# A change to a kernel

A Trainium2 kernel in Tile for eight cores. Each change is traced through the code before it is run; then its result is given, and at the end why.

## The inputs

From the reference program:

~~~python
D_MODEL = 1024
BATCH = 1
SEQ = 2048
DEPTH = 1
CHUNK = 64
N_MIXERS = 4
HEAD_DIM = 64
MIX_WIDTH = D_MODEL
MEM_LEN = 256
X_HEADS = 4
X_WIDTH = X_HEADS * HEAD_DIM
BRANCH_WIDTH = MIX_WIDTH + X_WIDTH
SG_BLOCK = 128
SG_GROUPS = 8
SG_GROUP_CH = MIX_WIDTH // SG_GROUPS
SWA_WINDOW = 128
SWA_Q_HEADS = MIX_WIDTH // HEAD_DIM
SWA_KV_HEADS = 2
SWA_GROUP = SWA_Q_HEADS // SWA_KV_HEADS
WINDOW_CHUNKS = SWA_WINDOW // CHUNK
BAND = (WINDOW_CHUNKS + 1) * CHUNK
REL_BUCKETS = 32
REL_MAX_DIST = 128
CONV_WIDTH = 31
SHORT_CONV_WIDTH = 3
D_FF = -(-8 * D_MODEL // (3 * 256)) * 256
DEEPNORM_ALPHA = (2 * DEPTH) ** 0.25
DEEPNORM_BETA = (8 * DEPTH) ** -0.25
LN_EPS = 1e-5
NEG_INF = -1e30
N_PER_TYPE = tuple(len(range(m, DEPTH, N_MIXERS)) for m in range(N_MIXERS))
kernel_name = 'hybrid_chunk_causal_interleaved_trunk'
_first_inputs = setup_float32
_narrow_inputs = setup_float32
~~~

The reference program's inputs, by name, type and shape, before any split over the cores:

~~~text
x: bfloat16 [1, 2048, 1024]
mem: bfloat16 [1, 256, 1024]
a_w_in: bfloat16 [1, 1024, 2304]
a_v_ln_g: bfloat16 [1, 1024]
a_v_ln_b: bfloat16 [1, 1024]
a_w_s: bfloat16 [1, 8, 128, 128]
a_b_s: bfloat16 [1, 8, 128]
b_w_in: bfloat16 [0, 1024, 1536]
b_sinks: bfloat16 [0, 16]
rel_bias: bfloat16 [32, 16]
c_w_in: bfloat16 [0, 1024, 2304]
c_conv_w: bfloat16 [0, 31, 1024]
c_conv_b: bfloat16 [0, 1024]
c_ln_g: bfloat16 [0, 1024]
c_ln_b: bfloat16 [0, 1024]
d_w_in: bfloat16 [0, 1024, 3328]
d_conv_w: bfloat16 [0, 3, 1024]
w_mem_kv: bfloat16 [1, 1024, 512]
w_o: bfloat16 [1, 1280, 1024]
ln1_g: bfloat16 [1, 1024]
ln1_b: bfloat16 [1, 1024]
ffn_w_in: bfloat16 [1, 1024, 5632]
ffn_w_down: bfloat16 [1, 2816, 1024]
ln2_g: bfloat16 [1, 1024]
ln2_b: bfloat16 [1, 1024]
~~~

## The kernel

This version passes the check below. Lines that stand in the diff are not repeated here, as marked.

~~~python
import concourse.bass as bass
import concourse.tile as tile
from concourse import mybir
from concourse.libnrt import PhysicalAddress, logical_to_physical_core_id
from concourse.masks import make_identity
from concourse.replica_groups import get_dma_mask_from_physical
F32 = mybir.dt.float32
F32R = mybir.dt.float32r
BF16 = mybir.dt.bfloat16
AF = mybir.ActivationFunctionType
OP = mybir.AluOpType
AX = mybir.AxisListType
P = 128
ALPHA = 2.0 ** 0.25
EPS = 1e-5
GROUPS = [list(range(8))]
# ... lines 17 to 24 stand in the diff
        "mem": (None, "core_a", None),
        "w_mem_kv": (None, None, ("core_b", "hbm")),
    }
def kernel(tc, ins, outs):
    nc = tc.nc
    out = outs[0]
    x, mem = ins["x"], ins["mem"]
    w_in = ins["a_w_in"][0].rearrange("(k p) n -> p k n", p=P)
    w_kv = ins["w_mem_kv"][0].rearrange("(p k) n -> p k n", p=P)
    w_o = ins["w_o"][0].rearrange("(k p) n -> p k n", p=P)
    w_f = ins["ffn_w_in"][0].rearrange("(k p) n -> p k n", p=P)
    w_d = ins["ffn_w_down"][0].rearrange("(k p) n -> p k n", p=P)
    with (
# ... lines 38 to 52 stand in the diff
        nc.vector.memset(ones[:], 1.0)
        mhalf = cp.tile([P, 1], F32, name="mhalf")
# ... lines 55 to 64 stand in the diff
        ws_sb = ap.tile([P, 8, P], BF16, name="ws_sb")
        vgb = cp.tile([16, P], BF16, name="vgb")
# ... lines 67 to 78 stand in the diff
        win[6] = load_in(6)
        win[7] = load_in(7)
        nc.sync.dma_start(out=ws_sb[:], in_=ins["a_w_s"][0].rearrange("g i j -> i g j"))
# ... lines 82 to 89 stand in the diff
        wo = []
        for c in range(5):
            w = wslot(f"wo{c}")
            v = w[:].rearrange("p a b -> p (a b)").rearrange("p (a b) -> p a b", a=2)
            nc.sync.dma_start(out=v, in_=w_o[:, 2 * c:2 * c + 2, :])
            wo.append(v)
        load_bc("ln1_g")
        load_bc("ln1_b")
        wf = {}
        for c in range(11):
            for half in range(2):
                w = wslot(f"wf{c}_{half}")
                nc.sync.dma_start(out=w[:], in_=w_f[:, :, half * DFF + c * 256: half * DFF + (c + 1) * 256])
                wf[c, half] = w
        load_bc("ln2_g")
        load_bc("ln2_b")
        wd = []
        for c in range(11):
            w = wslot(f"wd{c}")
# ... lines 109 to 154 stand in the diff
        with tc.collective(replica_groups=GROUPS, shared_outs=[kvg[:]], sems=1) as cc:
# ... lines 156 to 369 stand in the diff
~~~

## The check

Each version is built for the chip and then run in the instruction-level simulator with its race detector on. The run must end, and the outputs must be finite and agree with the reference within bounds. A version can fail by a data race, a semaphore race, a deadlock, NaN or inf, wrong values, a read of memory that it has not written, or a refusal by the build. The simulator fills memory that was never written with NaN and refuses most reads of bytes that still belong to an earlier tile. Tile gives a tile its slot at its first write; tiles of one tag take their slots in the order in which the code first writes them, while other ready work may be reordered; a deadlock over slots is found when the kernel is built.

## Change 1, to the kernel above

~~~diff
--- before.py
+++ after.py
@@ -17,8 +17,8 @@
 KT = 8
 NF = 22
 DFF = 2816
-J0 = 4
-NWARM = 10
+J0 = 5
+NWARM = 7
 def input_shard_spec():
     return {
         "x": (None, ("core_a", "core_b", "hbm"), None),
@@ -38,15 +38,17 @@
         tc.tile_pool(name="const", bufs=1) as cp,
         tc.tile_pool(name="act", bufs=1) as ap,
         tc.tile_pool(name="tmp", bufs=2) as tp,
-        tc.tile_pool(name="wts", bufs=18) as wp,
+        tc.tile_pool(name="wts", bufs=14) as wp,
         tc.tile_pool(name="mm", bufs=4, space=bass.MemoryType.PSUM) as pp,
-        tc.tile_pool(name="acc", bufs=2, space=bass.MemoryType.PSUM) as pacc,
-        tc.manual_schedule(engines={mybir.EngineType.PE, mybir.EngineType.SP}),
+        tc.tile_pool(name="acc", bufs=4, space=bass.MemoryType.PSUM) as pacc,
+        tc.manual_schedule(),
     ):
         def wslot(name):
             return wp.tile([P, KT, 256], BF16, name=name, tag="w")
         def ps(shape, dt=F32, name="ps"):
             return pp.tile(shape, dt, name=name, tag="mm")
+        def pa(shape, dt=F32, name="pa"):
+            return pacc.tile(shape, dt, name=name, tag="acc")
         ident = cp.tile([P, P], BF16, name="ident")
         make_identity(nc, ident[:])
         ones = cp.tile([P, 512], BF16, name="ones")
@@ -55,10 +57,14 @@
         nc.vector.memset(mhalf[:], -0.5)
         eps = cp.tile([P, 1], F32, name="eps")
         nc.vector.memset(eps[:], EPS)
+        scr = cp.tile([P, 1], F32, name="scr")
+        def preload(func):
+            nc.scalar.activation(out=scr[:], in_=eps[:], func=func)
+        preload(AF.Gelu_apprx_tanh)
         def load_in(c):
             w = wslot(f"win{c}")
             nc.sync.dma_start(out=w[:], in_=w_in[:, :, c * 256:(c + 1) * 256])
-            return w
+            return lambda k: w[:, k, :]
         x_sb = [ap.tile([P, 1024], BF16, name=f"x{t}") for t in range(2)]
         mem_sb = ap.tile([P, 1024], BF16, name="mem_sb")
         wkv_sb = ap.tile([P, KT, P], BF16, name="wkv_sb")
@@ -67,12 +73,16 @@
         l1 = cp.tile([16, P], BF16, name="l1")
         bs_bc = cp.tile([P, 8, P], BF16, name="bs_bc")
         bc = {nm: cp.tile([P, 1024], BF16, name=nm + "_bc") for nm in ("ln1_g", "ln1_b", "ln2_g", "ln2_b")}
+        bp = {nm: cp.tile([P, 256], BF16, name=nm + "_bp") for nm in ("ln2_g", "ln2_b")}
         def load_bc(nm):
             nc.sync.dma_start(out=bc[nm][:], in_=ins[nm][0:1, :].to_broadcast([P, 1024]))
         win = {}
-        nc.sync.dma_start(out=x_sb[0][:], in_=x[0, 0:P, :])
-        win[4] = load_in(4)
-        nc.sync.dma_start(out=x_sb[1][:], in_=x[0, P:2 * P, :])
+        for t in range(2):
+            nc.sync.dma_start(out=x_sb[t][:], in_=x[0, t * P:(t + 1) * P, :])
+        w4 = [ap.tile([P, 4, 256], BF16, name=f"w4_{h}") for h in range(2)]
+        for h in range(2):
+            nc.sync.dma_start(out=w4[h][:], in_=w_in[:, 4 * h:4 * h + 4, 1024:1280])
+        win[4] = lambda k: w4[k // 4][:, k % 4, :]
         win[5] = load_in(5)
         nc.sync.dma_start(out=mem_sb[:], in_=mem[0])
         nc.sync.dma_start(out=wkv_sb[:], in_=w_kv)
@@ -82,8 +92,9 @@
         win[8] = load_in(8)
         nc.sync.dma_start(out=vgb[0:8, :], in_=ins["a_v_ln_g"][0].rearrange("(g c) -> g c", c=P))
         nc.sync.dma_start(out=vgb[8:16, :], in_=ins["a_v_ln_b"][0].rearrange("(g c) -> g c", c=P))
+        win[0] = load_in(0)
         nc.sync.dma_start(out=bs_bc[:], in_=ins["a_b_s"][:].rearrange("o g i -> o (g i)").to_broadcast([P, 1024]).rearrange("p (g i) -> p g i", g=8))
-        for c in range(4):
+        for c in range(1, 4):
             win[c] = load_in(c)
         nc.sync.dma_start(out=l1[0:8, :], in_=ins["ln1_g"][0].rearrange("(g c) -> g c", c=P))
         nc.sync.dma_start(out=l1[8:16, :], in_=ins["ln1_b"][0].rearrange("(g c) -> g c", c=P))
@@ -109,46 +120,61 @@
             v = w[:].rearrange("p a b -> p (a b)").rearrange("p (a b) -> p a b", a=2)
             nc.sync.dma_start(out=v, in_=w_d[:, 2 * c:2 * c + 2, :])
             wd.append(v)
+        for nm in ("ln2_g", "ln2_b"):
+            for i in range(4):
+                nc.sync.dma_start(out=bp[nm][32 * i:32 * i + 32, :], in_=ins[nm][0:1, 256 * i:256 * i + 256].to_broadcast([32, 256]))
         warm = ps([P, 512], name="warm")
         for _ in range(NWARM):
             nc.tensor.matmul(warm[:], ones[:, 0:P], ones[:], start=True, stop=True)
         def transpose_rows(src, dst, cols):
-            tps = ps([P, KT, P], BF16, name="tps")
-            for k in range(KT):
-                nc.tensor.transpose(tps[:, k, :], src[:, k, :], ident[:])
-            nc.vector.tensor_copy(dst[:, 0:4, cols], tps[:, 0:4, :])
-            nc.scalar.copy(dst[:, 4:8, cols], tps[:, 4:8, :])
-        def ln_stats(src, t, name):
-            st = tp.tile([P, 2, 6], F32, name="st", tag="st")
-            for hh in range(2):
-                nc.vector.bn_stats(out=st[:, hh, :], in_=src[:, hh * 512:(hh + 1) * 512])
-            return ln_finish(st)
-        def ln_finish(st):
-            mv = tp.tile([P, 2], F32, name="mv", tag="mv")
-            nc.vector.bn_aggr(out=mv[:], in_=st[:].rearrange("p a b -> p (a b)"))
+            for h in range(2):
+                tps = ps([P, 4, P], BF16, name="tps")
+                for k in range(4):
+                    nc.tensor.transpose(tps[:, k, :], src[:, 4 * h + k, :], ident[:])
+                if h == 0:
+                    nc.vector.tensor_copy(dst[h][:, :, cols], tps[:])
+                else:
+                    nc.scalar.copy(dst[h][:, :, cols], tps[:])
+        def pair_tile(shape, name):
+            return [ap.tile(shape, BF16, name=f"{name}{h}") for h in range(2)]
+        def rstd_pool(mv):
             ve = tp.tile([P, 1], F32, name="ve", tag="ve")
             nc.gpsimd.tensor_scalar(out=ve[:], in0=mv[:, 1:2], scalar1=EPS, scalar2=None, op0=OP.add)
             rs = tp.tile([P, 1], F32, name="rs", tag="rs")
             nc.gpsimd.tensor_tensor(out=rs[:], in0=ve[:], in1=mhalf[:], op=OP.pow)
-            return mv, rs
-        xT = ap.tile([P, KT, 256], BF16, name="xT")
+            return rs
+        def aggr(st):
+            mv = tp.tile([P, 2], F32, name="mv", tag="mv")
+            nc.vector.bn_aggr(out=mv[:], in_=st[:].rearrange("p a b -> p (a b)"))
+            return mv
+        xT = pair_tile([P, 4, 256], "xT")
         z = [ap.tile([P, 1024], F32, name=f"z{t}", tag=f"ze{t}") for t in range(2)]
-        def v_chunk(c, t):
-            w = win[4 + c]
-            pv = ps([P, 256], name="pv")
-            for k in range(KT):
-                nc.tensor.matmul(pv[:], xT[:, k, t * P:(t + 1) * P], w[:, k, :], start=(k == 0), stop=(k == KT - 1))
+        def xTs(k, s):
+            return xT[k // 4][:, k % 4, s]
+        def rows(t):
+            return slice(t * P, (t + 1) * P)
+        def v_mm(pv, c, t, ks):
+            for k in ks:
+                nc.tensor.matmul(pv[:], xTs(k, rows(t)), win[4 + c](k), start=(k == 0), stop=(k == KT - 1))
+        def v_gelu(pv, c, t):
             nc.scalar.activation(out=z[t][:, c * 256:(c + 1) * 256], in_=pv[:], func=AF.Gelu_apprx_tanh)
+        def v_chunk(c):
+            pvs = [pa([P, 256], name="pv") for _ in range(2)]
+            for ks in (range(0, 4), range(4, 8)) if c == 0 else (range(8),):
+                for t in range(2):
+                    v_mm(pvs[t], c, t, ks)
+            for t in range(2):
+                v_gelu(pvs[t], c, t)
         for t in range(2):
-            transpose_rows(x_sb[t][:].rearrange("p (k c) -> p k c", k=KT), xT, slice(t * P, (t + 1) * P))
-            v_chunk(0, t)
-        v_chunk(1, 0)
-        v_chunk(1, 1)
-        memT = ap.tile([P, KT, P], BF16, name="memT")
+            transpose_rows(x_sb[t][:].rearrange("p (k c) -> p k c", k=KT), xT, rows(t))
+        v_chunk(0)
+        v_chunk(1)
+        stv = [tp.tile([P, 2, 6], F32, name=f"stv{t}", tag=f"stv{t}") for t in range(2)]
+        memT = pair_tile([P, 4, P], "memT")
         transpose_rows(mem_sb[:].rearrange("p (c k) -> p k c", k=KT), memT, slice(0, P))
         pkv = ps([P, P], name="pkv")
         for k in range(KT):
-            nc.tensor.matmul(pkv[:], wkv_sb[:, k, :], memT[:, k, :], start=(k == 0), stop=(k == KT - 1))
+            nc.tensor.matmul(pkv[:], wkv_sb[:, k, :], memT[k // 4][:, k % 4, :], start=(k == 0), stop=(k == KT - 1))
         kvT = ap.tile([P, P], F32, name="kvT")
         nc.vector.tensor_copy(kvT[:], pkv[:])
         kvg = ap.tile([P, 8, P], F32, name="kvg")
@@ -156,214 +182,312 @@
             (recv,) = cc.sems
             inc = cc.remote_dma_broadcast_einops(kvg[:], kvT[:], remote_sem=recv, repeat="R p f -> S p R f")
             cc.wait_inc(recv, inc, acquire=[kvg[:]])
-        for c in (2, 3):
-            for t in range(2):
-                v_chunk(c, t)
+        for t in range(2):
+            nc.vector.bn_stats(out=stv[t][:, 0, :], in_=z[t][:, 0:512])
+        v_chunk(2)
+        v_chunk(3)
+        nc.gpsimd.memset(ws_sb[0:64, :, 64:128], 0.0)
+        same_row = cp.tile([P, P], F32, name="same_row")
+        nc.gpsimd.memset(same_row[:], 0.0)
+        for d in range(-3, 4):
+            nc.gpsimd.affine_select(out=same_row[:], in_=same_row[:], compare_op=OP.not_equal, fill=1.0, base=32 * d, pattern=[[-1, P]], channel_multiplier=1)
+        cmask = cp.tile([P, 4], F32, name="cmask")
+        nc.gpsimd.memset(cmask[:], 0.0)
+        for i in range(4):
+            nc.gpsimd.memset(cmask[32 * i:32 * i + 32, i:i + 1], 1.0)
+        wT = pair_tile([P, 4, P], "wT")
+        transpose_rows(ws_sb[:], wT, slice(0, P))
         zn = [ap.tile([P, 1024], BF16, name=f"zn{t}") for t in range(2)]
+        mvs, rss = [], []
         for t in range(2):
-            mv, rs = ln_stats(z[t], t, "v")
-            nc.vector.tensor_scalar(out=zn[t][:], in0=z[t][:], scalar1=mv[:, 0:1], scalar2=rs[:], op0=OP.subtract, op1=OP.mult)
-        wT = ap.tile([P, 8, P], BF16, name="wT")
-        nc.gpsimd.memset(ws_sb[0:64, :, 64:128], 0.0)
-        transpose_rows(ws_sb[:], wT, slice(0, P))
+            nc.vector.bn_stats(out=stv[t][:, 1, :], in_=z[t][:, 512:1024])
+            mvs.append(aggr(stv[t]))
+            rss.append(rstd_pool(mvs[t]))
         qT = ap.tile([P, 2, 256], F32R, name="qT")
+        pq = ps([P, 2, 256], name="pq")
         for j in range(2):
-            pq = ps([P, 256], name="pq")
             for k in range(KT):
-                nc.tensor.matmul(pq[:], win[8][:, k, j * P:(j + 1) * P], xT[:, k, :], start=(k == 0), stop=(k == KT - 1))
-            nc.vector.tensor_scalar(out=qT[:, j, :], in0=pq[:], scalar1=0.125, scalar2=None, op0=OP.mult)
+                nc.tensor.matmul(pq[:, j, :], win[8](k)[:, j * P:(j + 1) * P], xTs(k, slice(0, 256)), start=(k == 0), stop=(k == KT - 1))
         pcol = ps([P, 16], BF16, name="pcol")
         nc.tensor.transpose(pcol[:], vgb[:], ident[0:16, 0:16])
         vcol = cp.tile([P, 16], F32, name="vcol")
-        nc.vector.tensor_copy(vcol[:], pcol[:])
-        T = ap.tile([P, 8, P], F32, name="T")
+        wsum = ap.tile([P, 8, P], F32, name="wsum")
+        pws = []
         for hh in range(2):
             pw = ps([P, 4, P], name="pw")
-            nc.tensor.matmul(pw[:], ones[:, 0:P], wT[:, hh * 4:(hh + 1) * 4, :], start=True, stop=True)
-            for g in range(4):
-                gg = hh * 4 + g
-                nc.vector.scalar_tensor_tensor(out=T[:, gg, :], in0=pw[:, g, :], scalar=vcol[:, 8 + gg:9 + gg], in1=bs_bc[:, gg, :], op0=OP.mult, op1=OP.add)
+            nc.tensor.matmul(pw[:], ones[:, 0:P], wT[hh][:], start=True, stop=True)
+            nc.scalar.copy(wsum[:, 4 * hh:4 * hh + 4, :], pw[:])
+        for t in range(2):
+            nc.vector.tensor_scalar(out=zn[t][:], in0=z[t][:], scalar1=mvs[t][:, 0:1], scalar2=rss[t][:], op0=OP.subtract, op1=OP.mult)
+        nc.vector.tensor_copy(vcol[:], pcol[:])
+        nc.vector.tensor_scalar(out=qT[:], in0=pq[:], scalar1=0.125, scalar2=None, op0=OP.mult)
+        T = ap.tile([P, 8, P], F32, name="T")
+        for g in range(8):
+            nc.gpsimd.scalar_tensor_tensor(out=T[:, g, :], in0=wsum[:, g, :], scalar=vcol[:, 8 + g:9 + g], in1=bs_bc[:, g, :], op0=OP.mult, op1=OP.add)
+        uT = [ap.tile([P, 2, 256], BF16, name=f"uT{c}") for c in range(4)]
+        br = [ap.tile([P, 2, 256], BF16, name=f"br{c}") for c in range(4)]
+        bra = [ap.tile([P, 256], BF16, name=f"bra{j}") for j in range(2)]
+        def u_mm(c):
+            pu = pa([P, 2, 256], name="pu")
+            for s in range(2):
+                for k in range(KT):
+                    nc.tensor.matmul(pu[:, s, :], win[c](k)[:, s * P:(s + 1) * P], xTs(k, slice(0, 256)), start=(k == 0), stop=(k == KT - 1))
+            return pu
+        def u_gelu(c, pu):
+            nc.scalar.activation(out=uT[c][:], in_=pu[:], func=AF.Gelu_apprx_tanh)
+        def mix_mm(c):
+            psv = ps([P, 2, 256], name="psv")
+            for s in range(2):
+                g = 2 * c + s
+                for t in range(2):
+                    nc.tensor.matmul(psv[:, s, rows(t)], zn[t][:, g * P:(g + 1) * P], wT[g // 4][:, g % 4, :], start=True, stop=True)
+            return psv
+        def mix_dve(c, psv):
+            mt = tp.tile([P, 2, 256], F32, name="mt", tag="mt")
+            for s in range(2):
+                g = 2 * c + s
+                nc.vector.scalar_tensor_tensor(out=mt[:, s, :].rearrange("p (a i) -> p a i", a=2), in0=psv[:, s, :].rearrange("p (a i) -> p a i", a=2), scalar=vcol[:, g:g + 1], in1=T[:, g:g + 1, :].to_broadcast([P, 2, P]), op0=OP.mult, op1=OP.add)
+            nc.gpsimd.tensor_tensor(out=br[c][:], in0=mt[:], in1=uT[c][:], op=OP.mult)
         kT = ap.tile([P, 2, 2, P], F32R, name="kT")
         vT = ap.tile([P, 2, 2, P], BF16, name="vT")
         kvg_v = kvg[:].rearrange("p (a c) m -> p c a m", a=2)
-        nc.vector.tensor_copy(kT[:], kvg_v[:, 0:2])
-        nc.vector.tensor_copy(vT[:], kvg_v[:, 2:4])
         e = [ap.tile([P, 4, 256], F32, name=f"e{t}", tag=f"ze{t}") for t in range(2)]
-        p = [ap.tile([P, 4, 256], BF16, name=f"p{t}", tag=f"pn{t}") for t in range(2)]
+        p = [[ap.tile([P, 2, 256], BF16, name=f"p{t}{par}", tag=f"pn{t}{par}") for par in range(2)] for t in range(2)]
+        sm = [tp.tile([P, 4], F32, name=f"sm{t}", tag=f"sm{t}") for t in range(2)]
+        nmx = [tp.tile([P, 4], F32, name=f"nmx{t}", tag=f"nmx{t}") for t in range(2)]
         def scores(t):
-            sm = tp.tile([P, 4], F32, name="sm", tag="sm")
-            nmx = tp.tile([P, 4], F32, name="nmx", tag="nmx")
             pscs = [ps([P, 2, 256], name="psc") for _ in range(2)]
             for j in range(2):
                 for par in range(2):
                     b0 = 64 * par
-                    nc.tensor.matmul(pscs[par][:, j, :], qT[b0:b0 + 64, j, t * P:(t + 1) * P], kT[b0:b0 + 64, j].rearrange("p a m -> p (a m)"), start=True, stop=True)
+                    nc.tensor.matmul(pscs[par][:, j, :], qT[b0:b0 + 64, j, rows(t)], kT[b0:b0 + 64, j].rearrange("p a m -> p (a m)"), start=True, stop=True)
             for par in range(2):
-                nc.vector.reduce_max(out=nmx[:, 2 * par:2 * par + 2], in_=pscs[par][:], axis=AX.X, negate=True)
+                nc.vector.reduce_max(out=nmx[t][:, 2 * par:2 * par + 2], in_=pscs[par][:], axis=AX.X, negate=True)
+            return pscs
+        def exps(t, pscs):
+            for par in range(2):
                 for j in range(2):
                     i = 2 * par + j
-                    nc.scalar.activation(out=e[t][:, i, :], in_=pscs[par][:, j, :], func=AF.Exp, bias=nmx[:, i:i + 1], accum_out=sm[:, i:i + 1])
+                    nc.scalar.activation(out=e[t][:, i, :], in_=pscs[par][:, j, :], func=AF.Exp, bias=nmx[t][:, i:i + 1], accum_out=sm[t][:, i:i + 1])
+        def softmax_norm(t):
             ri = tp.tile([P, 4], F32, name="ri", tag="ri")
-            nc.vector.reciprocal(out=ri[:], in_=sm[:])
+            nc.vector.reciprocal(out=ri[:], in_=sm[t][:])
             for i in range(4):
-                nc.vector.tensor_scalar(out=p[t][:, i, :], in0=e[t][:, i, :], scalar1=ri[:, i:i + 1], scalar2=None, op0=OP.mult)
-        uT = ap.tile([P, 8, 256], BF16, name="uT")
-        brT = ap.tile([P, 10, 256], BF16, name="brT")
-        def u_mix(g):
-            pu = ps([P, 256], name="pu")
-            for k in range(KT):
-                nc.tensor.matmul(pu[:], win[g // 2][:, k, (g % 2) * P:(g % 2 + 1) * P], xT[:, k, :], start=(k == 0), stop=(k == KT - 1))
-            nc.scalar.activation(out=uT[:, g, :], in_=pu[:], func=AF.Gelu_apprx_tanh)
-            psv = ps([P, 256], name="psv")
-            for t in range(2):
-                nc.tensor.matmul(psv[:, t * P:(t + 1) * P], zn[t][:, g * P:(g + 1) * P], wT[:, g, :], start=True, stop=True)
-            mt = tp.tile([P, 2, P], F32, name="mt", tag="mt")
-            nc.vector.scalar_tensor_tensor(out=mt[:], in0=psv[:].rearrange("p (a i) -> p a i", a=2), scalar=vcol[:, g:g + 1], in1=T[:, g:g + 1, :].to_broadcast([P, 2, P]), op0=OP.mult, op1=OP.add)
-            nc.vector.tensor_tensor(out=brT[:, g, :], in0=mt[:].rearrange("p a i -> p (a i)"), in1=uT[:, g, :], op=OP.mult)
-        pT = ap.tile([P, 4, 2, 256], BF16, name="pT")
+                nc.vector.tensor_scalar(out=p[t][i // 2][:, i % 2, :], in0=e[t][:, i, :], scalar1=ri[:, i:i + 1], scalar2=None, op0=OP.mult)
+        pT = [ap.tile([P, 2, 2, 256], BF16, name=f"pT{par}") for par in range(2)]
         V = ap.tile([P, 2, 2, P], BF16, name="V")
         def p_transpose(t):
-            ptp = ps([P, 4, 2, P], BF16, name="ptp")
-            for i in range(4):
-                for mc in range(2):
-                    nc.tensor.transpose(ptp[:, i, mc, :], p[t][:, i, mc * P:(mc + 1) * P], ident[:])
-            nc.vector.tensor_copy(pT[:, 0:2, :, t * P:(t + 1) * P], ptp[:, 0:2])
-            nc.scalar.copy(pT[:, 2:4, :, t * P:(t + 1) * P], ptp[:, 2:4])
+            for par in range(2):
+                ptp = ps([P, 2, 2, P], BF16, name="ptp")
+                for j in range(2):
+                    for mc in range(2):
+                        nc.tensor.transpose(ptp[:, j, mc, :], p[t][par][:, j, mc * P:(mc + 1) * P], ident[:])
+                if par == 0:
+                    nc.vector.tensor_copy(pT[par][:, :, :, rows(t)], ptp[:])
+                else:
+                    nc.scalar.copy(pT[par][:, :, :, rows(t)], ptp[:])
         def attn_out(j):
             pat = ps([P, 256], name="pat")
             for mc in range(2):
                 for par in range(2):
-                    nc.tensor.matmul(pat[64 * par:64 * par + 64, :], V[:, mc, j, 64 * par:64 * par + 64], pT[:, 2 * par + j, mc, :], start=(mc == 0), stop=(mc == 1))
-            nc.vector.tensor_copy(brT[:, 8 + j, :], pat[:])
-        scores(0)
-        scores(1)
+                    nc.tensor.matmul(pat[64 * par:64 * par + 64, :], V[:, mc, j, 64 * par:64 * par + 64], pT[par][:, j, mc, :], start=(mc == 0), stop=(mc == 1))
+            if j == 0:
+                nc.vector.tensor_copy(bra[j][:], pat[:])
+            else:
+                nc.scalar.copy(bra[j][:], pat[:])
+        pus = {}
+        for c in range(2):
+            pus[c] = u_mm(c)
+            u_gelu(c, pus[c])
+        preload(AF.Exp)
+        for c in range(2):
+            mix_dve(c, mix_mm(c))
+        nc.vector.tensor_copy(kT[:], kvg_v[:, 0:2])
+        sc0 = scores(0)
+        exps(0, sc0)
+        pus[2] = u_mm(2)
+        sc1 = scores(1)
+        exps(1, sc1)
+        nc.vector.tensor_copy(vT[:], kvg_v[:, 2:4])
+        softmax_norm(0)
+        u_gelu(2, pus[2])
+        pus[3] = u_mm(3)
+        u_gelu(3, pus[3])
+        preload(AF.Silu)
         pvt = ps([P, 2, 2, P], BF16, name="pvt")
         for j in range(2):
             for a in range(2):
                 nc.tensor.transpose(pvt[:, a, j, :], vT[:, j, a, :], ident[:])
         nc.vector.tensor_copy(V[:], pvt[:])
-        for g in range(6):
-            u_mix(g)
+        mix_dve(2, mix_mm(2))
+        softmax_norm(1)
+        mix_dve(3, mix_mm(3))
+        ya = [[None, None], [None, None]]
+        KORD = [0, 1, 2, 3, 8, 9, 4, 5, 6, 7]
+        def wo_mm(t, hh, ks):
+            if ya[t][hh] is None:
+                ya[t][hh] = pa([P, 512], name=f"ya{t}{hh}")
+            for kt in ks:
+                l = br[kt // 2][:, kt % 2, rows(t)] if kt < 8 else bra[kt - 8][:, rows(t)]
+                nc.tensor.matmul(ya[t][hh][:], l, wo[kt // 2][:, kt % 2, hh * 512:(hh + 1) * 512], start=(kt == KORD[0]), stop=(kt == KORD[-1]))
+        wo_mm(0, 0, KORD[:4])
+        wo_mm(0, 1, KORD[:4])
         p_transpose(0)
         p_transpose(1)
-        u_mix(6)
+        wo_mm(1, 0, KORD[:4])
         attn_out(0)
         attn_out(1)
-        u_mix(7)
         pcol2 = ps([P, 16], BF16, name="pcol2")
         nc.tensor.transpose(pcol2[:], l1[:], ident[0:16, 0:16])
         l1col = cp.tile([P, 16], F32, name="l1col")
         nc.vector.tensor_copy(l1col[:], pcol2[:])
-        ya = [pacc.tile([P, 1024], F32, name=f"ya{t}", tag="acc") for t in range(2)]
-        KORD = [8, 9, 0, 1, 2, 3, 4, 5, 6, 7]
-        def wo_mm(t, hh):
-            for kt in KORD:
-                nc.tensor.matmul(ya[t][:, hh * 512:(hh + 1) * 512], brT[:, kt, t * P:(t + 1) * P], wo[kt // 2][:, kt % 2, hh * 512:(hh + 1) * 512], start=(kt == KORD[0]), stop=(kt == KORD[-1]))
-        x1T = ap.tile([P, KT, 256], BF16, name="x1T")
-        n1 = [ap.tile([P, 1024], BF16, name=f"n1_{t}", tag=f"pn{t}") for t in range(2)]
+        x1T = pair_tile([P, 4, 256], "x1T")
+        n1 = [[ap.tile([P, 512], BF16, name=f"n1_{t}{hh}", tag=f"pn{t}{hh}") for hh in range(2)] for t in range(2)]
         r2 = [ap.tile([P, 1024], F32, name=f"r2_{t}", tag=f"ze{t}") for t in range(2)]
-        def ln1(t):
-            y = tp.tile([P, 1024], F32, name="y", tag="y")
-            st = tp.tile([P, 2, 6], F32, name="st", tag="st")
-            for hh in range(2):
-                s = slice(hh * 512, (hh + 1) * 512)
-                nc.vector.scalar_tensor_tensor(out=y[:, s], in0=x_sb[t][:, s], scalar=ALPHA, in1=ya[t][:, s], op0=OP.mult, op1=OP.add)
-                nc.vector.bn_stats(out=st[:, hh, :], in_=y[:, s])
-            mv, rs = ln_finish(st)
-            for hh in range(2):
-                s = slice(hh * 512, (hh + 1) * 512)
-                nc.vector.tensor_scalar(out=n1[t][:, s], in0=y[:, s], scalar1=mv[:, 0:1], scalar2=rs[:], op0=OP.subtract, op1=OP.mult)
+        def ytile(hh):
+            return tp.tile([P, 512], F32, name="y", tag=f"y{hh}")
+        st1 = [tp.tile([P, 2, 6], F32, name=f"st1_{t}", tag=f"st1_{t}") for t in range(2)]
+        y1 = [[ytile(hh) for hh in range(2)] for t in range(2)]
+        ln1mv = [None, None]
+        def halves(hh):
+            return slice(hh * 512, (hh + 1) * 512)
+        def ln1_half(t, hh):
+            nc.vector.scalar_tensor_tensor(out=y1[t][hh][:], in0=x_sb[t][:, halves(hh)], scalar=ALPHA, in1=ya[t][hh][:], op0=OP.mult, op1=OP.add)
+            nc.vector.bn_stats(out=st1[t][:, hh, :], in_=y1[t][hh][:])
+            if hh == 1:
+                mv = aggr(st1[t])
+                ln1mv[t] = (mv, rstd_pool(mv))
+        def ln1_apply(t):
+            mv, rs = ln1mv[t]
+            for hh in range(2):
+                nc.vector.tensor_scalar(out=n1[t][hh][:], in0=y1[t][hh][:], scalar1=mv[:, 0:1], scalar2=rs[:], op0=OP.subtract, op1=OP.mult)
         def x1_transpose(t):
-            tps = ps([P, KT, P], BF16, name="tps1")
-            for k in range(KT):
-                nc.tensor.transpose(tps[:, k, :], n1[t][:, k * P:(k + 1) * P], ident[:])
-            for k in range(KT):
-                o = x1T[:, k, t * P:(t + 1) * P]
-                if k % 2 == 0:
-                    nc.vector.tensor_scalar(out=o, in0=tps[:, k, :], scalar1=l1col[:, k:k + 1], scalar2=l1col[:, 8 + k:9 + k], op0=OP.mult, op1=OP.add)
-                else:
-                    nc.scalar.activation(out=o, in_=tps[:, k, :], func=AF.Identity, scale=l1col[:, k:k + 1], bias=l1col[:, 8 + k:9 + k])
+            for hh in range(2):
+                tps = ps([P, 4, P], BF16, name="tps1")
+                for k in range(4):
+                    nc.tensor.transpose(tps[:, k, :], n1[t][hh][:, k * P:(k + 1) * P], ident[:])
+                for k in range(4):
+                    o_ = x1T[hh][:, k, rows(t)]
+                    kk = 4 * hh + k
+                    if hh == 0:
+                        nc.vector.tensor_scalar(out=o_, in0=tps[:, k, :], scalar1=l1col[:, kk:kk + 1], scalar2=l1col[:, 8 + kk:9 + kk], op0=OP.mult, op1=OP.add)
+                    else:
+                        nc.scalar.activation(out=o_, in_=tps[:, k, :], func=AF.Identity, scale=l1col[:, kk:kk + 1], bias=l1col[:, 8 + kk:9 + kk])
         def residual(t):
-            nc.gpsimd.tensor_tensor(out=r2[t][:], in0=n1[t][:], in1=bc["ln1_g"][:], op=OP.mult)
+            for hh in range(2):
+                nc.gpsimd.tensor_tensor(out=r2[t][:, halves(hh)], in0=n1[t][hh][:], in1=bc["ln1_g"][:, halves(hh)], op=OP.mult)
             nc.gpsimd.tensor_tensor(out=r2[t][:], in0=r2[t][:], in1=bc["ln1_b"][:], op=OP.add)
         hT = ap.tile([P, NF, 256], BF16, name="hT")
+        FK = [0, 4, 1, 5, 2, 6, 3, 7]
         def ffn_in(f, c0, n):
             c, s = f // 2, f % 2
             pf = ps([P, 2, n], name="pf")
             for half in range(2):
-                for k in range(KT):
-                    nc.tensor.matmul(pf[:, half, :], wf[c, half][:, k, s * P:(s + 1) * P], x1T[:, k, c0:c0 + n], start=(k == 0), stop=(k == KT - 1))
+                for k in FK:
+                    nc.tensor.matmul(pf[:, half, :], wf[c, half][:, k, s * P:(s + 1) * P], x1T[k // 4][:, k % 4, c0:c0 + n], start=(k == FK[0]), stop=(k == FK[-1]))
             sl = tp.tile([P, n], F32, name="sl", tag="sl")
             nc.scalar.activation(out=sl[:], in_=pf[:, 0, :], func=AF.Silu)
             nc.vector.tensor_tensor(out=hT[:, f, c0:c0 + n], in0=sl[:], in1=pf[:, 1, :], op=OP.mult)
-        wo_mm(0, 0)
-        wo_mm(0, 1)
-        ln1(0)
-        wo_mm(1, 0)
+        wo_mm(0, 0, KORD[4:])
+        ln1_half(0, 0)
+        wo_mm(0, 1, KORD[4:])
+        ln1_half(0, 1)
+        wo_mm(1, 0, KORD[4:])
+        wo_mm(1, 1, KORD[:5])
+        ln1_apply(0)
         x1_transpose(0)
-        wo_mm(1, 1)
-        ln1(1)
-        for f in range(J0):
+        ln1_half(1, 0)
+        wo_mm(1, 1, KORD[5:])
+        ln1_half(1, 1)
+        ffn_in(0, 0, P)
+        ffn_in(1, 0, P)
+        ln1_apply(1)
+        ffn_in(2, 0, P)
+        x1_transpose(1)
+        for f in range(3, J0):
             ffn_in(f, 0, P)
-            if f == J0 - 2:
-                x1_transpose(1)
         residual(0)
         residual(1)
+        r2p = [ap.tile([P, 256], F32, name=f"r2p{j}") for j in range(4)]
+        for j in range(4):
+            for i in range(4):
+                nc.sync.dma_start(out=r2p[j][32 * i:32 * i + 32, :], in_=r2[1][32 * j:32 * j + 32, 256 * i:256 * i + 256])
         for f in range(J0):
             ffn_in(f, P, P)
         for f in range(J0, NF):
             ffn_in(f, 0, 256)
-        scr = cp.tile([P, 1], F32, name="scr")
-        nc.scalar.activation(out=scr[:], in_=hT[:, NF - 1, 0:1], func=AF.Sqrt, scale=0.0)
-        every = ap.tile([P, 2, 7, 1024], BF16, name="every")
-        o = [ap.tile([P, 1024], BF16, name=f"o{t}", tag=f"pn{t}") for t in range(2)]
-        oview = out[0].rearrange("(r t p) d -> t p r d", r=8, t=2)
-        yd = [pacc.tile([P, 1024], F32, name=f"yd{t}", tag="acc") for t in range(2)]
-        def down(t, c0, c1):
-            for f in range(NF):
-                nc.tensor.matmul(yd[t][:, c0:c1], hT[:, f, t * P:(t + 1) * P], wd[f // 2][:, f % 2, c0:c1], start=(f == 0), stop=(f == NF - 1))
-        def ln2(t, cuts):
-            y = tp.tile([P, 1024], F32, name="y", tag="y")
-            st = tp.tile([P, len(cuts) - 1, 6], F32, name="st2", tag="st2")
-            for i in range(len(cuts) - 1):
-                s = slice(cuts[i], cuts[i + 1])
-                nc.vector.scalar_tensor_tensor(out=y[:, s], in0=r2[t][:, s], scalar=ALPHA, in1=yd[t][:, s], op0=OP.mult, op1=OP.add)
-                nc.vector.bn_stats(out=st[:, i, :], in_=y[:, s])
-            mv = tp.tile([P, 2], F32, name="mv", tag="mv")
-            nc.vector.bn_aggr(out=mv[:], in_=st[:].rearrange("p a b -> p (a b)"))
+        preload(AF.Sqrt)
+        ev0 = ap.tile([P, 8, 1024], BF16, name="ev0")
+        evp = [ap.tile([P, 8, 256], BF16, name=f"evp{j}") for j in range(4)]
+        out0 = out[0].rearrange("(r t p) d -> t p r d", r=8, t=2)[0]
+        outp = out[0].rearrange("(r t j p) (i c) -> t j i p r c", r=8, t=2, j=4, i=4)[1]
+        def rstd_act(mv):
             sd = tp.tile([P, 1], F32, name="sd", tag="sd")
             nc.scalar.activation(out=sd[:], in_=mv[:, 1:2], func=AF.Sqrt, bias=eps[:])
-            rs = tp.tile([P, 1], F32, name="rs", tag="rs")
+            rs = tp.tile([P, 1], F32, name="rs2", tag="rs2")
             nc.vector.reciprocal(out=rs[:], in_=sd[:])
-            for hh in range(2):
-                s = slice(hh * 512, (hh + 1) * 512)
-                nc.vector.scalar_tensor_tensor(out=y[:, s], in0=y[:, s], scalar=mv[:, 0:1], in1=bc["ln2_g"][:, s], op0=OP.subtract, op1=OP.mult)
-                nc.vector.scalar_tensor_tensor(out=o[t][:, s], in0=y[:, s], scalar=rs[:], in1=bc["ln2_b"][:, s], op0=OP.mult, op1=OP.add)
-        with tc.collective(replica_groups=GROUPS, shared_outs=[every[:]], sems=2) as cc:
-            def gather(t):
-                for arm in tc.SwitchCoreId([mybir.EngineType.Pool, mybir.EngineType.SP], n=256):
-                    r = arm.logical % 8
-                    base = arm.logical - r
-                    dst = PhysicalAddress.from_phys(logical_to_physical_core_id(base, arm.node_id_4), node_id=arm.node_id_4)
-                    if r == 0:
-                        if t == 0:
-                            cc.wait_entry_barrier(synchronizes=[every[:]])
-                        n = 0
-                        for q in range(1, 8):
-                            src = logical_to_physical_core_id(base + q, arm.node_id_4)
-                            n += get_dma_mask_from_physical(src, dst.phys).bit_count()
-                        cc.wait_inc(cc.sems[t], n, acquire=[every[:, t]])
-                        nc.sync.dma_start(out=oview[t][:, 0, :], in_=o[t][:])
-                        nc.sync.dma_start(out=oview[t][:, 1:8, :], in_=every[:, t])
-                    else:
-                        cc.remote_dma(every[:, t, r - 1, :], o[t][:], remote_sem=cc.sems[t], pid=dst.pnc, routing_id=dst.rid,
+            return rs
+        def down_t0():
+            st = tp.tile([P, 2, 6], F32, name="st2", tag="st2")
+            ys = []
+            for hh in range(2):
+                yd = pa([P, 512], name="yd")
+                for f in range(NF):
+                    nc.tensor.matmul(yd[:], hT[:, f, 0:P], wd[f // 2][:, f % 2, halves(hh)], start=(f == 0), stop=(f == NF - 1))
+                y = ytile(hh)
+                nc.vector.scalar_tensor_tensor(out=y[:], in0=r2[0][:, halves(hh)], scalar=ALPHA, in1=yd[:], op0=OP.mult, op1=OP.add)
+                nc.vector.bn_stats(out=st[:, hh, :], in_=y[:])
+                ys.append(y)
+            mv = aggr(st)
+            for hh in range(2):
+                nc.vector.scalar_tensor_tensor(out=ys[hh][:], in0=ys[hh][:], scalar=mv[:, 0:1], in1=bc["ln2_g"][:, halves(hh)], op0=OP.subtract, op1=OP.mult)
+            rs = rstd_act(mv)
+            for hh in range(2):
+                nc.vector.scalar_tensor_tensor(out=ev0[:, 0, halves(hh)], in0=ys[hh][:], scalar=rs[:], in1=bc["ln2_b"][:, halves(hh)], op0=OP.mult, op1=OP.add)
+        def down_piece(j):
+            r0 = P + 32 * j
+            yd = pa([P, 256], name="ydp")
+            for f in range(NF):
+                for i in range(4):
+                    nc.tensor.matmul(yd[32 * i:32 * i + 32, :], hT[:, f, r0:r0 + 32], wd[f // 2][:, f % 2, 256 * i:256 * i + 256], start=(f == 0), stop=(f == NF - 1))
+            y = tp.tile([P, 256], F32, name="yp", tag="yp")
+            nc.vector.scalar_tensor_tensor(out=y[:], in0=r2p[j][:], scalar=ALPHA, in1=yd[:], op0=OP.mult, op1=OP.add)
+            st = tp.tile([P, 1, 6], F32, name="stp", tag="stp")
+            nc.vector.bn_stats(out=st[:, 0, :], in_=y[:])
+            sx = tp.tile([P, 4, 6], F32, name="sx", tag="sx")
+            nc.vector.tensor_tensor(out=sx[:], in0=st[:].to_broadcast([P, 4, 6]), in1=cmask[:].rearrange("p (a o) -> p a o", o=1).to_broadcast([P, 4, 6]), op=OP.mult)
+            return y, sx
+        def finish_piece(j, y, sx):
+            pst = ps([P, 4, 6], name="pst")
+            nc.tensor.matmul(pst[:].rearrange("p a b -> p (a b)"), same_row[:], sx[:].rearrange("p a b -> p (a b)"), start=True, stop=True)
+            mv = aggr(pst)
+            nc.vector.scalar_tensor_tensor(out=y[:], in0=y[:], scalar=mv[:, 0:1], in1=bp["ln2_g"][:], op0=OP.subtract, op1=OP.mult)
+            rs = rstd_act(mv)
+            nc.vector.scalar_tensor_tensor(out=evp[j][:, 0, :], in0=y[:], scalar=rs[:], in1=bp["ln2_b"][:], op0=OP.mult, op1=OP.add)
+        bufs = [ev0] + evp
+        with tc.collective(replica_groups=GROUPS, shared_outs=[b[:] for b in bufs], sems=5) as cc:
+            down_t0()
+            for j in range(4):
+                y, sx = down_piece(j)
+                finish_piece(j, y, sx)
+            for arm in tc.SwitchCoreId([mybir.EngineType.Pool, mybir.EngineType.SP], n=256):
+                r = arm.logical % 8
+                base = arm.logical - r
+                dst = PhysicalAddress.from_phys(logical_to_physical_core_id(base, arm.node_id_4), node_id=arm.node_id_4)
+                if r == 0:
+                    n = 0
+                    for q in range(1, 8):
+                        src = logical_to_physical_core_id(base + q, arm.node_id_4)
+                        n += get_dma_mask_from_physical(src, dst.phys).bit_count()
+                    cc.wait_entry_barrier(synchronizes=[b[:] for b in bufs])
+                    for i, b in enumerate(bufs):
+                        cc.wait_inc(cc.sems[i], n, acquire=[b[:]])
+                        if i == 0:
+                            nc.sync.dma_start(out=out0, in_=b[:])
+                        else:
+                            for c in range(4):
+                                nc.sync.dma_start(out=outp[i - 1][c], in_=b[32 * c:32 * c + 32])
+                else:
+                    for i, b in enumerate(bufs):
+                        cc.remote_dma(b[:, r, :], b[:, 0, :], remote_sem=cc.sems[i], pid=dst.pnc, routing_id=dst.rid,
                                       dma_engine_mask=get_dma_mask_from_physical(arm.pa.phys, dst.phys))
-            down(0, 0, 512)
-            down(0, 512, 1024)
-            ln2(0, [0, 512, 1024])
-            gather(0)
-            down(1, 0, 512)
-            down(1, 512, 768)
-            down(1, 768, 1024)
-            ln2(1, [0, 512, 768, 1024])
-            gather(1)
~~~

### Trace

1. Hunks in order.
 - Constants: J0 4→5, NWARM 10→7.
 - Pools: "wts" 18→14 slots, "acc" becomes four one-bank slots, `manual_schedule()` covers every engine, and `preload` is new.
 - Inputs: chunk 4 moves to two `w4` tiles in "act"; `win[0]` loads earlier; `bp` is added.
 - Front half: xT, memT, wT become pairs; `same_row`, `cmask`, `wsum` are new; T moves to gpsimd; u, mix and attention are reordered.
 - Middle: `wo` sums are split; ln1 works by halves; `r2p` is filled by DMA from r2[1].
 - Tail: t=1 is computed in four pieces of 32 rows; `ev0` and `evp` are shared buffers with 5 semaphores.

2. Does PSUM fit? "mm" has 4 slots and "acc" 4, all of at most 2048 B: `warm`, `pq`, `psv`, `pu`, `pf`, `ya`. 4 + 4 = 8 banks, exactly PSUM.

3. Does SBUF fit? Per partition in bytes, small tiles padded to 32.
 - const: ident 256, ones 1024, mhalf/eps/scr 96, vgb+l1 512, bs_bc 2048, bc 8192, bp 1024, same_row 512, cmask 32, vcol+l1col 128 = 13824.
 - act, first part: x 4096, mem 2048, wkv 2048, ws 2048, w4 4096, xT 4096, ze 8192, memT 2048, kvT 512, kvg 4096, wT 2048, zn 4096, qT 2048, wsum 4096, T 4096 = 49664.
 - act, rest: uT 4096, br 4096, bra 1024, kT 2048, vT 1024, pn 4096, pT 4096, V 1024, x1T 4096, hT 11264, r2p 4096, ev0 16384, evp 16384 = 73728. Act is 123392.
 - tmp: mt 2048, y0+y1 4096, sl 1024, yp 1024, small tags 768 = 8960, twice 17920.
 - wts: 14 × 4096 = 57344.
 The sum is 212480. The Trainium skill's SBUF size table leaves 224 − 16, about 208 KiB. It fits by a few hundred bytes; a fifteenth weight slot would not. The margin is thin and remains a risk.

4. Can SP stall for ever on 14 slots? Order of tag "w": win5,6,7,8,0,1,2,3 are 0..7, wo 8..12, wf 13..34, wd 35..45. Load 13 takes the last fresh slot. Load 14 needs tile 0 (win5), freed by v_chunk(1). Load 18 (wf[2,1]), the last needed by `ffn_in(4, ...)`, needs tile 4 (win0), freed by u_mm(0). Load 34 needs tile 20 (wf[3,1]), freed by ffn_in(7). Load 45 needs tile 31 (wf[9,0]), freed by ffn_in(19). Behind these on SP stand `bp` and `r2p`, read only after all of the ffn. No weight load waits on something behind it.

5. Does the "acc" ring cycle? Eight `pv`, four `pu`, four `ya`, two `yd`, four `ydp`. ya00 needs pu0, read by u_gelu(0); ya11 needs pu3, read by u_gelu(3), which ACT issues before any work on ya. yd needs ya00, read by ln1_half(0,0). Each predecessor is earlier in every queue.

6. The "mm" ring: pq, pcol, pw, pw fill four. psv(0) needs any one of them released; even pq is released by the qT op, which on DVE waits only for zn, vcol and earlier work. Then psv0, psv1, psc×2, and the second psc pair waits for mix_dve(0) and (1), which DVE issues before kT. pvt needs exps(0), ahead of u_gelu(2) on ACT. `mt` has two slots: the third needs the gpsimd multiply of chunk 0, whose uT and T are earlier. No cycle.

7. Do accumulation groups damage each other? `pq`, `pu`, `pf` finish the first half before the second `start=True`; clearing has_written bits keeps the data. The split ya sums start at KORD[0]=0 and stop at KORD[-1]=7, each in its own bank, so PE work between them is harmless; `KORD[:5]` and `KORD[5:]` partition the list. In `down_piece`, four groups are open in one bank on partitions 32i..32i+31. By the Trainium skill's PSUM page the zero region is bank × quadrant, so `start=(f == 0)` of i=3 leaves i=0 alone. Start partition 96 is among the allowed 0/32/64/96.

8. Piece layout, j=0, i=3: yd[96+q, c] is row 128+q, column 768+c. `r2p[0][96:128]` takes r2[1][0:32, 768:1024], and bp[96:128] takes columns 768..1023. j=3: r0 = 224, last row 255. The DMAs read r2 after residual(1) in program order, so Tile orders them. All agree.

9. Statistics: affine_select fills where 32d + p − j = 0, d = −3..3, so same_row is 1 where p ≡ j mod 32. cmask column a is 1 on quadrant a. The matmul gives pst[p,a,:] the six numbers of quadrant a for that row; bn_aggr combines four sets of 256. Operands are fp32 on both sides. All of st, cmask and same_row are written first. sx's two inputs start at partition 0.

10. gpsimd operands: T reads wsum, vcol, bs_bc, all SBUF; `pw` is copied out by ACT first. The br multiply reads mt and uT, also SBUF. No PSUM operand reaches gpsimd. Whether the builder accepts scalar_tensor_tensor there is not stated by the Trainium skill; it stays open, with no evidence against it.

11. First reads: preload reads eps after its memset; scr is never read. w4 covers k 0..3 and 4..7 of columns 1024..1279, chunk 4. The ws_sb memset precedes its transposes. bra0 and bra1 are written by attn_out before KORD[4:] reads 8 and 9. n1 reuses the tags of p after p_transpose, e those of z after zn.

12. Final exchange: does the local write to `ev0[:, 0]` meet a remote write? Core r writes slot r of the root, r ≥ 1; the root's DVE writes slot 0. Different bytes. On the root, `cc.wait_inc(cc.sems[i], n, acquire=[b[:]])` takes one semaphore per buffer, seven senders each, and the output DMA reads b after the acquire and after the DVE write. Senders read b[:, 0], a tracked local write. Each buffer has its own tag, so no earlier tile occupied it. A local write to a shared_out inside the collective is new; no printed line makes it conflict with the barrier. No semaphore has increments from two buffers.

13. Output views: 8·2·4·32 = 2048 rows; outp[j][c] is [32, 8, 256], matching `b[32 * c:32 * c + 32]`; out0 is [128, 8, 1024]. Every row is stored once.

14. Weighing: no certain fault was met. The riskiest new access is the DVE write into shared buffers beside remote writes, closed by the distinct slot index r and the acquire of b. Behind it stand the thin SBUF margin and the gpsimd operation. The forecast is that the version will pass.

Verdict before the run: it passes the check (chance of passing: 75 in 100).

### Result

The version was refused by the build.

~~~text
ValueError: I-503: Engine Pool is invalid for TensorScalarPtr instruction. Must be DVE. A scalar_tensor_tensor runs only on the Vector engine (DVE), and the compiler refuses the program. Use nc.vector.scalar_tensor_tensor
~~~

## Trying a fix

Step 10 left open whether the builder accepts this operation. The message settles it: `scalar_tensor_tensor` lowers to TensorScalarPtr, which is invalid on engine Pool and must run on DVE. The change introduced the fault by building T with `nc.gpsimd.scalar_tensor_tensor` over `range(8)`; the earlier kernel used `nc.vector` for it. That all operands lie in SBUF does not help, because the refusal concerns the engine. The repair must issue the same arithmetic on the Vector engine. It can stay at the same place, after the writes of `wsum` and `vcol` and before `mix_dve(0)`, so the SBUF copy `wsum` and the new order are kept. Every other printed `scalar_tensor_tensor` is already on `nc.vector`; the other printed gpsimd arithmetic is `tensor_tensor` and the immediate-scalar `tensor_scalar`, both used there before the change.

~~~diff
--- before.py
+++ after.py
@@ -224,5 +224,5 @@
         T = ap.tile([P, 8, P], F32, name="T")
         for g in range(8):
-            nc.gpsimd.scalar_tensor_tensor(out=T[:, g, :], in0=wsum[:, g, :], scalar=vcol[:, 8 + g:9 + g], in1=bs_bc[:, g, :], op0=OP.mult, op1=OP.add)
+            nc.vector.scalar_tensor_tensor(out=T[:, g, :], in0=wsum[:, g, :], scalar=vcol[:, 8 + g:9 + g], in1=bs_bc[:, g, :], op0=OP.mult, op1=OP.add)
         uT = [ap.tile([P, 2, 256], BF16, name=f"uT{c}") for c in range(4)]
         br = [ap.tile([P, 2, 256], BF16, name=f"br{c}") for c in range(4)]
~~~

The refused instruction becomes the form the message names. On DVE it stands behind the `qT` op, so `pq` is released before it, and its `wsum` input comes from ACT copies issued ahead of every `u_gelu`; no slot cycle arises. Space is unchanged. The build stopped early, so a second fault may be hidden, most likely in the thin SBUF margin or the local writes to the shared buffers. A pass is more likely than not. Chance of passing: 68 in 100.

The patched version passed the check.

The run confirms that the engine named for `T` was the fault; the patched version was not run on a chip. The patch cures it, and gives up the move of `T` to Pool, while the `wsum` copies stay. "The repair must issue the same arithmetic on the Vector engine" is too strong: Pool's `tensor_tensor`, used for `br`, could multiply and then add.

## Why change 1 failed

The deciding rule comes from the build's message: a `scalar_tensor_tensor` is accepted on the Vector engine only, wherever its operands lie. Copying `pw` into `wsum` dealt with Pool's lack of PSUM access, which is a separate rule. Before the change the same formula ran on `nc.vector` with `in0=pw[:, g, :]`, and the engine name protected it.

On a chip. The build refuses this version, so no program exists and nothing reaches a chip.

The trace in hindsight. Step 10 reached the line and wrote that acceptance on gpsimd "stays open, with no evidence against it", after testing only that no PSUM operand was present. Legality of memory stood in for legality of the operation, and step 14 placed the doubt last and forecast a pass.

The printed code gave a hint, though not the rule. The replaced lines used `nc.vector.scalar_tensor_tensor`, every other printed use stays on `nc.vector`, and the Pool arithmetic kept from the passing kernel is `tensor_scalar` with an immediate and `tensor_tensor`. The new Pool call was thus the first of its kind in the printed code, on a path that every build takes, while the risk that step 14 put first already had its closing lines.

The recounts hold: 212480 B of about 208 KiB, eight PSUM banks, and weight loads 0 to 45. The trace named no second fault, and the patched version showed none in the check.

To carry over. When a change issues an instruction on `nc.gpsimd`, check that the engine accepts that instruction as well as that its operands are in SBUF; the build accepts `scalar_tensor_tensor` on the Vector engine only.
